# A change to a kernel

A Trainium2 kernel in raw Bass for eight cores. Each change is traced through the code before it is run; then its result is given, and at the end why.

## The inputs

From the reference program:

~~~python
D_MODEL = 2048
BATCH = 8
SEQ = 2048
DEPTH = 1
CHUNK = 64
SUB_CHUNK = 16
N_SUB = CHUNK // SUB_CHUNK
A_HEADS = 8
A_HEAD_DIM = 128
A_WIDTH = A_HEADS * A_HEAD_DIM
B_HEADS = 4
B_KEY_DIM = 128
B_VAL_DIM = 256
B_KEY_WIDTH = B_HEADS * B_KEY_DIM
B_VAL_WIDTH = B_HEADS * B_VAL_DIM
GK_RANK = 16
GATE_LOGIT_NORMALIZER = 16.0
IN_WIDTH = 4 * A_WIDTH + 2 * B_KEY_WIDTH + 2 * B_VAL_WIDTH + GK_RANK + 2 * D_MODEL
FFN_HIDDEN = -(-(8 * D_MODEL) // (3 * 256)) * 256
N_MOD = 6
EPS = 1e-6
kernel_name = "hgrn2_gla_parallel_hybrid_adaln"
def setup_inputs(seed: int = 0) -> dict:
    key = jax.random.key(seed)
    ks = jax.random.split(key, 20)
    D, L = D_MODEL, DEPTH
    def nrm(k, shape, s):
        return jax.random.normal(k, shape, jnp.float32) * s
    return {
        "x": nrm(ks[0], (BATCH, SEQ, D), 1.0),
        "c": nrm(ks[1], (BATCH, D), 1.0),
        "w_ada": nrm(ks[2], (L, D, N_MOD * D), 0.5 * D ** -0.5),
        "b_ada": nrm(ks[3], (L, N_MOD * D), 0.01),
        "norm1_w": 1.0 + nrm(ks[4], (L, D), 0.02),
        "w_in": nrm(ks[5], (L, D, IN_WIDTH), D ** -0.5),
        "w_gk2": nrm(ks[6], (L, GK_RANK, B_KEY_WIDTH), GK_RANK ** -0.5),
        "b_gk2": nrm(ks[7], (L, B_KEY_WIDTH), 0.01),
        "lb_param": nrm(ks[8], (L + 1, A_WIDTH), 0.5),
        "a_norm_w": 1.0 + nrm(ks[9], (L, A_HEAD_DIM), 0.02),
        "b_norm_w": 1.0 + nrm(ks[10], (L, B_VAL_DIM), 0.02),
        "w_up_a": nrm(ks[11], (L, A_WIDTH, D), A_WIDTH ** -0.5),
        "w_up_b": nrm(ks[12], (L, B_VAL_WIDTH, D), B_VAL_WIDTH ** -0.5),
        "w_o": nrm(ks[13], (L, D, D), D ** -0.5),
        "norm2_w": 1.0 + nrm(ks[14], (L, D), 0.02),
        "w_ffn_in": nrm(ks[15], (L, D, 2 * FFN_HIDDEN), D ** -0.5),
        "w_ffn_out": nrm(ks[16], (L, FFN_HIDDEN, D), FFN_HIDDEN ** -0.5),
        "final_norm_w": 1.0 + nrm(ks[17], (D,), 0.02),
    }
~~~

## The kernel

This version passes the check below. Parts that the changes do not touch are left out, as marked.

~~~python
import numpy as np
import concourse.bass as bass
import concourse.mybir as mybir
from concourse.bass_utils import run_bass_kernel_spmd
from contextlib import ExitStack
F32 = mybir.dt.float32
BF16 = mybir.dt.bfloat16
AF = mybir.ActivationFunctionType
ALU = mybir.AluOpType
D = 2048
T = 2048
ST = 1024
NST = T // ST
EPS = 1e-6
KB = 1024
# ... lines 16 to 25 left out
SM_CT = 167
NSM = 183
HEADS = [('B', 0), ('A', 0), ('A', 1), ('B', 1), ('A', 2), ('A', 3), ('B', 2), ('A', 4), ('A', 5), ('B', 3), ('A', 6), ('A', 7)]
NSTEP = {'A': 8, 'B': 12, 'C': 8}
TAIL = {
    'A': [['T1'], ['A0', 'KV0'], ['A1'], ['O00', 'KV1'], ['N0'], ['O10'], ['N1'], []],
    'B': [['A0', 'KV0'], ['A1'], ['O00'], ['O01', 'KV1'], ['N0'], ['O10'], ['O11'], ['N1']],
}
# ... lines 34 to 40 stand in the diff
    steps, n = {}, 0
    for at, parts in counts:
        mine = steps.setdefault(at, [])
        for _ in range(parts):
            if n % 4 == 0 and n > 0:
                mine.append(('turn', blk + n // 4 - 1))
            mine.append(('part', blk + n // 4, n % 4))
            n += 1
# ... lines 49 to 56 left out
FINAL = [5, 6, 7, 4, 0, 1, 2, 3, 8, 9, 10, 11, 12, 13, 14, 15]
# ... lines 58 to 60 left out
class Count:
# ... lines 62 to 66 left out
    def up(self, key=None, by=1):
        self.n += by
        if key is not None:
            self.marks[key] = self.n
        return by
    def at(self, key):
        return self.marks.get(key, 1) if Count.counting else self.marks[key]
# ... lines 74 to 77 left out
        self.at = {}
class NoIns:
    def then_inc(self, sem, by=1):
        return self
class NoEngine:
    def wait_ge(self, sem, value):
        return None
# ... lines 85 to 88 left out
    def activation(self, *a, **k):
        return NoIns()
# ... lines 91 to 102 left out
    def dma_start(self, *a, **k):
        return NoIns()
def build_nc():
    nc = bass.Bass("TRN2", target_bir_lowering=False, dynamic_dma_scratch_size=4096)
    def din(name, shape):
        return nc.dram_tensor(name, list(shape), F32, kind="ExternalInput").ap()
# ... lines 109 to 121 left out
    outT = nc.dram_tensor("outT", [16, 128, T], F32, kind="ExternalOutput").ap()
    es = ExitStack()
    with es:
        R1b = es.enter_context(nc.sbuf_tensor("R1", [128, 64 * KB // 4], F32))
# ... lines 126 to 128 left out
        PBb = es.enter_context(nc.psum_tensor("PB", [128, 4096], F32))
# ... lines 130 to 139 left out
        def H(t, hf):
            return t[:, hf * 512:hf * 512 + 512]
        def part_of(t, n):
            lo, width = PARTS[n]
            return t[:, lo:lo + width]
# ... lines 145 to 174 left out
        xres = [r23(58 * KB + fc * 4096, 1024, F32) if fc < 8 else r1(32 * KB + (fc - 8) * 4096, 1024, F32) for fc in range(16)]
# ... lines 176 to 190 left out
        rsG = F5
# ... lines 192 to 218 left out
        class SevenLong:
            def __init__(self, kh, keeps):
# ... lines 221 to 232 left out
                B = {name: (lambda k, n, lo=lo, hf=hf: chunks(lo + k, n, hf))
# ... lines 234 to 278 left out
        def bank(b):
            return PBb[:, b * 512:(b + 1) * 512]
        pt_bf = PBb[:, 2048:2560].bitcast(BF16)
        pq = PBb[:, 2048:3072]
        pr = PBb[:, 3072:4096]
        B_T, B_A, B_S, B_O = 4, 5, 6, 7
        def sem(name):
            return Count(es.enter_context(nc.semaphore(name)), name)
        full_pd = [sem(f"product_full_{i}") for i in range(2)]
# ... lines 288 to 294 left out
        act_norm = sem("norm_root_done")
# ... lines 296 to 304 left out
        dve_y = sem("mixer_output_written")
        dve_mg = sem("merged_written")
        dve_res = sem("normed_residual_written")
        dve_out = sem("output_scaled")
        product7 = sem("part_product_done")
        act_seven = sem("part_read_by_scalar")
        dve_seven = sem("part_read_by_vector")
# ... lines 312 to 317 left out
        osem = [es.enter_context(nc.semaphore(f"output_stored_{i}")) for i in range(16)]
        csem = {k: es.enter_context(nc.semaphore(f"constant_landed_{k}")) for k in ('cm', 'm2', 'ident', 'smalls', 'wgk2', 'wgkl', 'm128', *EARLY)}
        pd = Uses()
# ... lines 321 to 334 left out
        def pair_of(u):
            return (u % 4) // 2
# ... lines 337 to 347 left out
        def pd_ap(key, n=512):
            c = (spare[key] if key in spare else pd.at[key] % 4) * 512
            return PBb[:, c:c + n]
        def wait_product(e, key):
            if key in spare:
                e.wait_ge(full[spare[key]].h, banks[spare[key]].at[key])
            else:
                u = pd.at[key]
                e.wait_ge(full_pd[pair_of(u)].h, level(u))
        def wait_evicted(e, key):
            if key in spare:
                wait_bank_read(e, spare[key], key)
            else:
                u = pd.at[key]
                e.wait_ge(free_pd[pair_of(u)].h, level(u))
# ... lines 363 to 378 left out
        def slot_ap(key, n, dt=BF16):
# ... lines 380 to 387 left out
        def wait_pair_free(e, u):
            wait_left(e, pair_of(u))
            if u >= 4 and u % 2 == 0:
                e.wait_ge(free_pd[pair_of(u)].h, 2 * (u // 4))
        def pe_half(e, key, wkey, chunks, hf, each=None, width=128):
# ... lines 393 to 403 left out
            ins.then_inc(full_pd[p].h, full_pd[p].up(key))
        def pe_seven(e, key, prev, w1, w2, X, read_c, t1):
# ... lines 406 to 422 left out
            else:
                e.wait_ge(act_seven.h, act_seven.at((prev, 'c11')))
                e.wait_ge(dve_seven.h, dve_seven.at((prev, 'u2')))
# ... lines 426 to 441 left out
            e.wait_ge(dve_seven.h, dve_seven.at((key, 'u3')))
# ... lines 443 to 445 left out
            e.wait_ge(dve_seven.h, dve_seven.at((key, 'c22')))
# ... lines 447 to 459 left out
        def pe_squares(e, src, acc, key, first, last, halves=(0, 1)):
# ... lines 461 to 509 left out
        def pe_front(e, s, i, slot):
# ... lines 511 to 513 left out
            if kind == 'B' and slot == 2:
                for f in range(2):
# ... lines 516 to 520 left out
                    e.matmul(bank(u % 4), wgk2[:, h * 128:(h + 1) * 128], gkl[:, f * 512:f * 512 + 512],
                             start=True, stop=True).then_inc(full_pd[p].h, full_pd[p].up(('gk2', s, i, f)))
# ... lines 523 to 527 left out
        def pe_values(e, s, i, part):
# ... lines 529 to 539 left out
            ins.then_inc(full_pd[p].h, full_pd[p].up(key))
# ... lines 541 to 546 left out
        def pe_step(e, s, i, step):
# ... lines 548 to 554 left out
            elif step in ('T1', 'K'):
                if i == 0 and s > 0:
                    e.wait_ge(act_norm.h, act_norm.at(('rsG', s - 1)))
# ... lines 558 to 573 left out
            elif step[:2] == 'KV':
# ... lines 575 to 577 left out
                wait_bank_free(e, B_S)
# ... lines 579 to 671 left out
        def pe_ada_steps(e, steps):
            for step in steps:
                blk = step[1]
                if step[0] == 'turn':
                    bank_use(B_O, ('turn', blk))
                    wait_bank_free(e, B_O)
                    wait_bank_read(e, B_S, ('ada', blk))
                    pe_ada_turn(e, blk, bank(B_O), full[B_O], ('turn', blk))
                else:
                    kq = step[2]
                    if kq == 0:
                        bank_use(B_S, ('ada', blk))
                        wait_bank_free(e, B_S)
                    pe_ada_part(e, blk, kq, B_S * 512, full[B_S], ('ada', blk))
        def act_ada_steps(e, steps):
            for step in steps:
                if step[0] == 'turn':
                    blk = step[1]
                    e.wait_ge(full[B_S].h, full[B_S].at(('ada', blk)))
                    e.activation(out=row_of(blk), in_=bank(B_S), func=AF.Copy).then_inc(free[B_S].h, free[B_S].up())
# ... lines 692 to 701 left out
        def load_ada_steps(e, steps):
            for step in steps:
                if step[0] == 'part':
                    _, blk, kq = step
# ... lines 706 to 717 left out
        def pe_seven_add(e, X, key, two_ago, first):
# ... lines 719 to 726 left out
            def two_ago_read(name):
                if two_ago is not None:
                    e.wait_ge(dve_seven.h, dve_seven.at((two_ago, name)))
# ... lines 730 to 743 left out
            e.wait_ge(dve_seven.h, dve_seven.at((key, 'x12a')))
# ... lines 745 to 747 left out
            e.wait_ge(dve_seven.h, dve_seven.at((key, 'x22b')))
# ... lines 749 to 787 left out
        def wait_banks_67(e):
            e.wait_ge(free[B_S].h, banks[B_S].n)
            e.wait_ge(free[B_O].h, banks[B_O].n)
        def pe_ffn(e, s, before):
# ... lines 792 to 829 left out
            if s + 1 < NST:
# ... lines 831 to 836 left out
        def plain_quarter(s, q):
            return q == 3 and s + 1 < NST
        def pe_hidden(e, s, q, hf):
            def chunk(kc):
# ... lines 841 to 843 left out
                else:
                    e.wait_ge(dve_seven.h, dve_seven.at((('f', s, jj), ('c21', 'out2')[hf])))
            return chunk
        def pe_fo_plain(e, s, q):
            rows = actT[0:GROUP[q]]
            for fc in range(16):
                for hf in range(2):
                    pe_half(e, ('fo', s, q, fc, hf), ('fo', s, q, fc), rows, hf, each=pe_hidden(e, s, q, hf) if fc == 0 else None)
                if fc == 1:
                    e.wait_ge(act_norm.h, act_norm.at(('rsD', s, 1)))
# ... lines 854 to 856 left out
        def pe_fo_two(e, s, q):
# ... lines 858 to 864 left out
            p = pair_of(u[0])
            for hf in (1, 0):
                for kc, row in enumerate(rows):
                    ins = e.matmul(bank(u[hf] % 4), w[:, kc * 128:(kc + 1) * 128], H(row, hf), start=kc == 0, stop=kc == len(rows) - 1)
                ins.then_inc(full_pd[p].h, full_pd[p].up(('fo', s, q, 1, hf)))
        def pe_fo_pair(e, s, q, n, extra):
            key = ('fo7', s, q, 2 + 2 * n)
# ... lines 872 to 874 left out
            pe_seven_add(e, seven_l[q], key, ('fo7', s, q, 2 * n - 2) if n > 1 else None, n == 0)
        def pairs_left(keys):
            first = (pd.n % 4) // 2
            odd = keys[-1] if len(keys) % 2 == 0 else keys[-2]
            left[first] = [(dve_seven, (odd, 'x12b'))]
            left[1 - first] = [(dve_seven, (odd, 'x21')), (dve_seven, (keys[-1], 'x21'))]
        def pe_fo(e, s, q):
            pe_fo_two(e, s, q)
            e.wait_ge(act_norm.h, act_norm.at(('rsD', s, 1)))
            for n in range(7):
                pe_fo_pair(e, s, q, n, (4, 5))
            pairs_left([('fo7', s, q, 2 + 2 * n) for n in range(7)])
        def pe_fo_squares(e, s, before):
# ... lines 888 to 909 stand in the diff
                    before = [(fc, part)]
            pe_fo_squares(e, s, before)
        def pe_fo_part(e, s, fc, part):
            key = ('fo', s, 3, fc, part)
            u = pd_use(key)
            p = pair_of(u)
            wait_pair_free(e, u)
            wait_loaded(e, ('fo', s, 3, fc))
            w = slot_ap(('fo', s, 3, fc), 2048)
            rows = actT[0:GROUP[3]]
            for kc, row in enumerate(rows):
                ins = e.matmul(pd_ap(key, PARTS[part][1]), w[:, kc * 128:(kc + 1) * 128], part_of(row, part), start=kc == 0, stop=kc == len(rows) - 1)
            ins.then_inc(full_pd[p].h, full_pd[p].up(key))
        def tensor_program(e):
            e.wait_ge(dve_small.h, dve_small.at('ones'))
            e.wait_ge(act_small.h, act_small.at('cond'))
            def turn(n):
# ... lines 927 to 929 left out
                wait_bank_read(e, B_S, ('ada', blk))
                pe_ada_turn(e, blk, bank(B_O), full[B_O], ('turn', blk))
            def add_chunks(g):
                for part in range(4):
# ... lines 934 to 949 left out
                    if g == 3:
                        done = full_pd[pair_of(pd.at[key])]
                        ins.then_inc(done.h, done.up(key))
                for hf in range(2):
                    key = ('k', 0, 0, hf)
                    if g == 0:
                        e.wait_ge(csem['k'], 16)
                        spare_use(B_T + hf, key)
                        e.wait_ge(act_norm.h, act_norm.at(('rsA',)))
# ... lines 959 to 962 left out
            for n, blk in enumerate(OPEN):
                bank_use(B_S, ('ada', blk))
                wait_bank_free(e, B_S)
                for kq in range(4):
                    pe_ada_part(e, blk, kq, B_S * 512, full[B_S], ('ada', blk))
# ... lines 968 to 982 left out
        def act_rsqrt(e, dst, src, n, key):
            e.activation(out=dst, in_=src, func=AF.Ln, bias=EPS, scale=1.0 / n).then_inc(act_norm.h, act_norm.up())
            e.wait_ge(act_norm.h, act_norm.n)
            e.activation(out=dst, in_=dst, func=AF.Exp, scale=-0.5).then_inc(act_norm.h, act_norm.up(key))
# ... lines 987 to 989 left out
        def act_front_part(e, s, i, slot):
# ... lines 991 to 993 left out
            if kind == 'A':
                if slot < 2:
                    if slot == 0:
# ... lines 997 to 999 left out
                        elif s > 0:
                            e.wait_ge(dve_out.h, dve_out.at(('out', s - 1, 15)))
# ... lines 1002 to 1012 left out
                if slot in (4, 5):
                    if slot == 4 and i == 1 and s > 0:
                        for k in range(8):
                            e.wait_ge(osem[k], 16 * s)
# ... lines 1017 to 1062 left out
        def act_gk_low(e, s):
# ... lines 1064 to 1070 left out
            e.activation(out=gkl, in_=pd_ap(key, 1024), func=AF.Copy).then_inc(read_of(key).h, read_of(key).up(by=2))
        def act_step(e, s, i, step):
            S = set_of(i)
            dv, ne, C, nch = geom(i)
            if step in ('V0', 'V1', 'T1', 'K'):
# ... lines 1076 to 1078 left out
                e.activation(out=dst, in_=pt_bf, func=AF.Copy).then_inc(free[B_T].h, free[B_T].up())
            elif step[0] == 'O':
# ... lines 1081 to 1089 left out
                e.activation(out=o_sb[ec if ne > 1 else hf], in_=bank(B_A), func=AF.Copy).then_inc(act_tail.h, act_tail.up(('o', s, i, hf, ec)))
                e.activation(out=S.SQ[ec], in_=bank(B_A), func=AF.Square).then_inc(free[B_A].h, free[B_A].up())
            elif step[0] == 'N':
# ... lines 1093 to 1099 left out
                e.activation(out=rstd_t, in_=bank(nb), func=AF.Ln, bias=EPS, scale=1.0 / dv).then_inc(free[nb].h, free[nb].up())
# ... lines 1101 to 1115 left out
        def act_row_pd(e, blk):
# ... lines 1117 to 1119 left out
            e.activation(out=row_of(blk), in_=PBb[:, c:c + 512], func=AF.Copy).then_inc(read_of(key).h, read_of(key).up())
        def act_merge(e, s):
# ... lines 1122 to 1132 left out
            def gates7(fc):
                X, key = seven_m, ('m', s, fc)
                if fc > 3:
                    e.wait_ge(dve_seven.h, dve_seven.at((('m', s, fc - 2), 'c12')))
# ... lines 1137 to 1143 left out
                e.wait_ge(dve_seven.h, dve_seven.at((key, 'c22')))
                e.activation(out=plain('mb', 1, fc), in_=X.U3, func=AF.Sigmoid).then_inc(act_seven.h, act_seven.up((key, 'c22')))
                e.wait_ge(dve_seven.h, dve_seven.at((key, 'c21')))
                e.activation(out=plain('mb', 0, fc), in_=seven_bank(key, 2), func=AF.Sigmoid).then_inc(act_seven.h, act_seven.up((key, 'c21')))
                e.wait_ge(dve_seven.h, dve_seven.at((key, 'c12')))
# ... lines 1149 to 1161 left out
        def act_p1(e, key, dst):
            e.wait_ge(product7.h, product7.at((key, 'P1')))
            e.activation(out=dst, in_=seven_bank(key, 0), func=AF.Copy).then_inc(act_seven.h, act_seven.up((key, 'p1')))
        def act_out(e, s):
            def square(fc):
# ... lines 1167 to 1169 left out
                e.activation(out=sqD[fc % 2], in_=xres[fc], func=AF.Square).then_inc(act_sq.h, act_sq.up(('o', s, fc, 1)))
            for n, fc in enumerate(OUT7):
                key = ('o7', s, fc)
                A, _, B = (bank(b) for b in out_set.get(key, (0, 0, 0)))
# ... lines 1174 to 1177 left out
                e.activation(out=B, in_=A, func=AF.Copy).then_inc(act_seven.h, act_seven.up((key, 'seed')))
# ... lines 1179 to 1183 left out
            for hf in range(2):
                for fc in range(OUT_LAST, 16):
# ... lines 1186 to 1188 left out
                    e.activation(out=H(sqD[fc % 2], hf), in_=H(xres[fc], hf), func=AF.Square).then_inc(act_sq.h, act_sq.up(('o', s, fc, hf)))
                    if hf == 1:
                        act_norm2(e, s, 0, NORM2[fc - OUT_LAST])
        def out_written(e, s, fc, hf):
            if 2 <= fc < OUT_LAST:
                key = ('o7', s, fc // 2 * 2)
                e.wait_ge(dve_seven.h, dve_seven.at((key, 'x12b' if fc % 2 == 0 else 'x21')))
# ... lines 1196 to 1209 left out
        def act_ffn(e, s):
# ... lines 1211 to 1227 left out
            def gate7(jj):
# ... lines 1229 to 1231 left out
                elif jj > 4:
                    e.wait_ge(dve_seven.h, dve_seven.at((('f', s, jj - 2), 'out2')))
                act_p1(e, key, X.U2[jj % 2])
                e.wait_ge(product7.h, product7.at((key, 'P2')))
                if jj > 3:
                    e.wait_ge(dve_seven.h, dve_seven.at((('f', s, jj - 1), 'c21')))
                e.activation(out=sgA, in_=seven_bank(key, 0), func=AF.Silu).then_inc(act_seven.h, act_seven.up((key, 'c11')))
                e.wait_ge(dve_seven.h, dve_seven.at((key, 'c12')))
                e.activation(out=X.U2[jj % 2], in_=seven_bank(key, 3), func=AF.Silu).then_inc(act_seven.h, act_seven.up((key, 'c12')))
            one = iter(range(17)) if s + 1 < NST else iter(())
            two = iter(range(17, 33)) if s + 1 < NST else iter(())
            def ahead(parts):
                for k in parts:
# ... lines 1245 to 1247 left out
                    elif k == 16:
                        e.wait_ge(pe_sq.h, pe_sq.at(('n', 15)))
                        act_rsqrt(e, pr, pr, D, ('rsN', s + 1))
# ... lines 1251 to 1256 left out
            for q in range(4):
# ... lines 1258 to 1263 left out
                if plain_quarter(s, q):
                    for fc in range(16):
# ... lines 1266 to 1269 left out
                        e.activation(out=sqG[fc % 2], in_=xres[fc], func=AF.Square).then_inc(act_sq.h, act_sq.up(('g', s, fc)))
# ... lines 1271 to 1275 left out
            if s + 1 < NST:
                act_gk_low(e, s + 1)
                e.wait_ge(pe_sq.h, pe_sq.at(('g', s, 15)))
                act_rsqrt(e, rsG, pq, D, ('rsG', s))
        def wait_seed(e, n, plain, pairs):
            if n < 2:
                wait_evicted(e, (*plain, n, 1))
            else:
                e.wait_ge(dve_seven.h, dve_seven.at(((pairs, *plain[1:], 2 * n - 2 if n > 2 else 4), 'x21')))
        def act_fo_seed(e, s, q, n):
            key = ('fo7', s, q, 2 + 2 * n)
            A, _, B = (bank(b) for b in out_set.get(key, (0, 0, 0)))
            wait_seed(e, n, ('fo', s, q), 'fo7')
            e.wait_ge(product7.h, product7.at((key, 'P1')))
            e.activation(out=B, in_=A, func=AF.Copy).then_inc(act_seven.h, act_seven.up((key, 'seed')))
        def act_fo_last(e, s):
            def square(fc):
                if fc >= 2:
# ... lines 1294 to 1300 stand in the diff
                square(2 * n if n > 0 else 1)
                if n > 0:
# ... lines 1303 to 1324 stand in the diff
                e.wait_ge(dve_seven.h, dve_seven.at((key, 'x12b' if fc % 2 == 0 else 'x21')))
            else:
                wait_evicted(e, ('fo', s, 3, fc, 1 if fc < 2 else part))
        def scalar_program(e):
            e.wait_ge(csem['smalls'], 16)
            e.wait_ge(dve_small.h, dve_small.at('ones'))
            e.activation(out=condw.rearrange("p (k w) -> p k w", w=32)[:, :, 0:1], in_=sm(SM_CT, 16).rearrange("p (k o) -> p k o", o=1),
                         func=AF.Silu).then_inc(act_small.h, act_small.up('cond'))
# ... lines 1333 to 1341 left out
            def row(n):
                blk = OPEN[n]
                e.wait_ge(full[B_S].h, full[B_S].at(('ada', blk)))
                e.activation(out=row_of(blk), in_=bank(B_S), func=AF.Copy).then_inc(free[B_S].h, free[B_S].up())
# ... lines 1346 to 1353 left out
            act_rsqrt(e, rsA, pq, D, ('rsA',))
# ... lines 1355 to 1363 left out
            for s in range(NST):
# ... lines 1365 to 1370 left out
        def dve_turn(e, blk, src, rd):
            e.tensor_tensor(out=mod[:, 4 * blk:4 * blk + 4], in0=src, in1=sm(SM_BADA + 4 * blk, 4), op=ALU.add).then_inc(rd.h, rd.up())
        def dve_turn_pd(e, blk):
            key = ('turn', blk)
            wait_product(e, key)
            c = (pd.at[key] % 4) * 512
# ... lines 1377 to 1442 left out
        def dve_step(e, s, i, step):
            S = set_of(i)
            dv, ne, C, nch = geom(i)
            if step[0] == 'A':
                hf = int(step[1])
                e.wait_ge(full[B_A].h, full[B_A].at((step, s, i)))
                e.tensor_tensor(out=mask_buf(i, hf), in0=bank(B_A), in1=m2 if C == 64 else m128, op=ALU.mult).then_inc(free[B_A].h, free[B_A].up())
            elif step[:2] == 'KV':
# ... lines 1451 to 1461 left out
                for ci in range(nch):
# ... lines 1463 to 1465 left out
                    ins = e.scalar_tensor_tensor(out=state(ci + 1), in0=state(ci), scalar=col(S.ebl, c), in1=bank(bk)[:, sl * dv:(sl + 1) * dv],
# ... lines 1467 to 1492 left out
        def dve_whole(e, s, fc):
            if fc == FINAL[0]:
                e.wait_ge(act_norm.h, act_norm.at(('rsG', s)))
            wait_evicted(e, ('fo', s, 3, fc, 1))
            e.scalar_tensor_tensor(out=xres[fc], in0=xres[fc], scalar=sm(SM_NF + fc), in1=rsG, op0=ALU.mult, op1=ALU.mult).then_inc(
                dve_out.h, dve_out.up(('out', s, fc)))
        def dve_heads(e, s):
            blk = 8
            due = []
# ... lines 1502 to 1509 stand in the diff
                        for fc in [next(ends) for _ in range(FINISH[slot])]:
                            dve_whole(e, s - 1, fc)
                    while due:
                        dve_norm(e, s, *due.pop(0))
                    if i > 0:
                        for step in TAIL[HEADS[i - 1][0]][slot] if slot < 8 else ():
                            dve_step(e, s, i - 1, step)
                            if step[0] == 'N':
                                due.append((i - 1, int(step[1])))
                    if s == 0 and (i, slot - 1) in ADA_AT:
                        dve_turn_pd(e, blk)
                        blk += 1
# ... lines 1522 to 1541 left out
        def dve_u2(e, key, X, n):
            e.wait_ge(act_seven.h, act_seven.at((key, 'p1')))
            e.wait_ge(product7.h, product7.at((key, 'P6')))
            e.tensor_tensor(out=X.U2[n % 2], in0=seven_bank(key, 1), in1=X.U2[n % 2], op=ALU.add).then_inc(dve_seven.h, dve_seven.up((key, 'u2')))
        def dve_u3(e, key, X, n):
            e.wait_ge(product7.h, product7.at((key, 'P7')))
            dve_self(e, dve_seven)
            e.tensor_tensor(out=X.U3, in0=seven_bank(key, 2), in1=X.U2[n % 2], op=ALU.add).then_inc(dve_seven.h, dve_seven.up((key, 'u3')))
        def dve_c22(e, key, X):
            e.wait_ge(product7.h, product7.at((key, 'P5')))
            e.wait_ge(dve_seven.h, dve_seven.at((key, 'u3')))
            e.tensor_tensor(out=X.U3, in0=seven_bank(key, 3), in1=X.U3, op=ALU.add).then_inc(dve_seven.h, dve_seven.up((key, 'c22')))
        def dve_c21(e, key, X, n, mark):
            e.wait_ge(product7.h, product7.at((key, 'P4')))
            e.tensor_tensor(out=seven_bank(key, 2), in0=seven_bank(key, 2), in1=X.U2[n % 2], op=ALU.add).then_inc(dve_seven.h, dve_seven.up((key, mark)))
        def dve_c12(e, key, X, n):
            e.wait_ge(product7.h, product7.at((key, 'P3')))
            e.tensor_tensor(out=seven_bank(key, 3), in0=seven_bank(key, 3), in1=X.U2[n % 2], op=ALU.add).then_inc(dve_seven.h, dve_seven.up((key, 'c12')))
# ... lines 1560 to 1576 left out
        def dve_merge(e, s):
            due = []
            for slot in range(8):
                while due:
                    dve_norm(e, s, *due.pop(0))
# ... lines 1582 to 1585 left out
            def up(name, fc):
                for hf in range(2):
                    dst = H(Fw[2 * (fc % 3) + (name == 'ub')], hf)
                    if fc < 2:
                        wait_evicted(e, ('mb' if name == 'ub' else 'ma', s, fc, 1))
                    else:
                        e.wait_ge(act_seven.h, act_seven.at((('m', s, fc), 'c12')))
                    key = (name, s, fc, hf)
                    e.wait_ge(full[4 + hf].h, full[4 + hf].at(key))
                    e.tensor_tensor(out=dst, in0=bank(4 + hf), in1=dst, op=ALU.mult).then_inc(free[4 + hf].h, free[4 + hf].up())
# ... lines 1596 to 1631 left out
        def dve_out_part(e, s, fc, hf):
            gt = col(mod, 32 + fc)
            if fc < 2:
# ... lines 1635 to 1637 left out
                e.scalar_tensor_tensor(out=xres[fc], in0=pd_ap(key, 1024), scalar=gt, in1=xres[fc], op0=ALU.mult, op1=ALU.add).then_inc(
                    read_of(key).h, read_of(key).up(by=2))
            else:
# ... lines 1641 to 1643 left out
                e.scalar_tensor_tensor(out=H(xres[fc], hf), in0=pd_ap(key), scalar=gt, in1=H(xres[fc], hf), op0=ALU.mult, op1=ALU.add).then_inc(
# ... lines 1645 to 1657 left out
        def dve_seven_add(e, X, key, nxt, gate, wait_x, between=None):
            fc = key[-1]
            A, Dd, B = (bank(b) for b in out_set.get(key, (0, 0, 0)))
            def add(name, part, out, f, hf, after=None):
                e.wait_ge(product7.h, product7.at((key, part)))
                if after is None:
                    wait_x(f)
                else:
                    e.wait_ge(dve_seven.h, dve_seven.at((key, after)))
                e.scalar_tensor_tensor(out=H(xres[f], hf), in0=out, scalar=col(mod, gate + f), in1=H(xres[f], hf), op0=ALU.mult, op1=ALU.add).then_inc(
                    dve_seven.h, dve_seven.up((key, name)))
            def sums(key, *names):
# ... lines 1670 to 1674 left out
            sums(key, 'S4')
# ... lines 1676 to 1678 left out
            if between is not None:
                between()
            add('x22b', 'P7', B, fc + 1, 1, 'x22a')
            if nxt is not None:
                sums(nxt, 'S3', 'S1')
            add('x12b', 'P3', Dd, fc, 1, 'x12a')
            if nxt is not None:
                sums(nxt, 'S2')
            add('x21', 'P4', B, fc + 1, 0)
        def dve_fo(e, s, q):
            X, first = seven_l[q], ('fo7', s, q, 2)
# ... lines 1690 to 1694 left out
            def whole(fc):
# ... lines 1696 to 1698 left out
                e.scalar_tensor_tensor(out=xres[fc], in0=pd_ap(key, 1024), scalar=col(mod, 80 + fc), in1=xres[fc], op0=ALU.mult, op1=ALU.add).then_inc(
                    read_of(key).h, read_of(key).up(by=2))
            e.wait_ge(dve_seven.h, dve_seven.n)
# ... lines 1702 to 1708 left out
            dve_s(e, first, *weights_of(first), X, 'S2')
            make('T4')
            last = 7 if q < 3 else (FO_LAST - 2) // 2
            for n in range(last):
                key = ('fo7', s, q, 2 + 2 * n)
                nxt = ('fo7', s, q, 4 + 2 * n) if n + 1 < last else ('f', s, G0[q + 1]) if q < 3 else None
                dve_seven_add(e, X, key, nxt, 80, lambda f: dve_gated(e, s, q, f), (lambda: whole(1)) if n == 0 else None)
        def dve_gated(e, s, q, fc):
# ... lines 1717 to 1732 stand in the diff
                e.wait_ge(act_norm.h, act_norm.at(('rsG', s, part)))
            fo_written(e, s, fc, part)
            e.scalar_tensor_tensor(out=part_of(xres[fc], part), in0=part_of(xres[fc], part), scalar=sm(SM_NF + fc), in1=part_of(rsG, part),
                                   op0=ALU.mult, op1=ALU.mult).then_inc(dve_out.h, dve_out.up(('out', s, fc, part)))
        def dve_norm2(e, s, hf, n):
            for _ in range(n):
                k = norm2_at.get(('dve', s, hf), 0)
                norm2_at[('dve', s, hf)] = k + 1
                if 1 <= k <= 16:
                    c = k - 1
                    if c == 0:
                        e.wait_ge(act_norm.h, act_norm.at(('rsD', s, hf)))
# ... lines 1745 to 1747 left out
                    e.tensor_tensor(out=tmE[c % 4], in0=H(xres[c], hf), in1=H(rsD, hf), op=ALU.mult).then_inc(dve_res.h, dve_res.up(('tm', s, hf, c)))
        def dve_ffn(e, s):
            def times(j, hf=None):
                if hf is None:
# ... lines 1752 to 1762 left out
            def sums(jj, *names):
# ... lines 1764 to 1767 left out
            def out2(jj):
                key = ('f', s, jj)
                e.wait_ge(act_seven.h, act_seven.at((key, 'c12')))
                e.wait_ge(dve_seven.h, dve_seven.at((key, 'c22')))
                e.tensor_tensor(out=H(actT[local(jj)], 1), in0=X.U3, in1=X.U2[jj % 2], op=ALU.mult).then_inc(dve_seven.h, dve_seven.up((key, 'out2')))
            def pair7(jj, begins, ends):
# ... lines 1774 to 1777 left out
                sums(jj, 'S4')
                dve_u3(e, key, X, jj)
                if not ends:
                    sums(jj + 1, 'S3', 'S1')
                dve_c22(e, key, X)
                if not ends:
                    sums(jj + 1, 'S2')
                dve_c21(e, key, X, jj, 'c21 sum')
                e.wait_ge(act_seven.h, act_seven.at((key, 'c11')))
                e.wait_ge(dve_seven.h, dve_seven.n)
                e.tensor_tensor(out=H(actT[local(jj)], 0), in0=seven_bank(key, 2), in1=sgA, op=ALU.mult).then_inc(dve_seven.h, dve_seven.up((key, 'c21')))
# ... lines 1789 to 1811 left out
            def ahead():
                for c in pull:
                    if c == 0:
                        e.wait_ge(act_norm.h, act_norm.at(('rsN', s + 1)))
# ... lines 1816 to 1819 left out
            for q in range(4):
# ... lines 1821 to 1824 left out
                if plain_quarter(s, q):
                    for fc in range(16):
# ... lines 1827 to 1829 left out
                        e.scalar_tensor_tensor(out=xres[fc], in0=pd_ap(key, 1024), scalar=col(mod, 80 + fc), in1=xres[fc], op0=ALU.mult, op1=ALU.add).then_inc(
# ... lines 1831 to 1835 left out
        def vector_program(e):
# ... lines 1837 to 1852 left out
            for g in range(4):
                if g == 0:
                    e.wait_ge(act_norm.h, act_norm.at(('rsA',)))
# ... lines 1856 to 1889 left out
        def load(e, key, src, n, sem_, last, dt=BF16):
            i = ring.take(key)
            if ring.user[i] is not None:
                c, k = ring.user[i]
                e.wait_ge(c.h, c.at(k))
            e.dma_start(out=slot_ap(key, n, dt), in_=src).then_inc(wsem[i], 16)
            ring.user[i] = (sem_, last)
# ... lines 1897 to 1900 left out
        def load_tile(e, key, src, n=2048):
            last = (*key, 1)
            load(e, key, src, n, full_pd[pair_of(pd.at[last])], last)
        def load_ada(e, blk, sem_, key):
            for kq in range(4):
                load(e, ('ada', blk, kq), w_ada_d[blk * 4 + kq], 2048, pe_ada if kq < 3 else sem_, ('ada', blk, kq) if kq < 3 else key)
        def gpsimd_program(e):
# ... lines 1908 to 1916 left out
            for s in range(NST):
                blk = 8
                for i, (kind, h) in enumerate(HEADS):
# ... lines 1920 to 1923 left out
                    for n, (name, at) in enumerate(tiles):
                        if s == 0 and i == 0 and name in EARLY:
                            continue
                        if kind == 'B' and name in ('v0', 'v1'):
                            last = ('vt', s, i, 3)
                            load(e, (name, s, i), w_in_d[at], 2048, full_pd[pair_of(pd.at[last])], last)
                        else:
                            load_tile(e, (name, s, i), w_in_d[at])
                        if s == 0 and (i, 2 * n) in ADA_AT:
                            load_ada(e, blk, full_pd[pair_of(pd.at[('ada', blk)])], ('ada', blk))
# ... lines 1934 to 1950 left out
                for fc in range(16):
                    if 2 <= fc < OUT_LAST:
                        load(e, ('o', s, fc), w_o_d[fc], 2048, product7, (('o7', s, fc // 2 * 2), 'P4'))
                    else:
                        load_tile(e, ('o', s, fc), w_o_d[fc])
                one = iter(range(17)) if s + 1 < NST else iter(())
                two = iter(range(17, 33)) if s + 1 < NST else iter(())
                def ahead(parts):
                    for k in parts:
                        if k < 16:
                            load(e, ('x', s + 1, 0, k), xT[k, :, (s + 1) * ST:(s + 2) * ST], 1024, pe_sq, ('n', k), F32)
                        elif k > 16:
                            c = k - 17
                            load(e, ('x', s + 1, 1, c), xT[c, :, (s + 1) * ST:(s + 2) * ST], 1024, act_h, ('h', s + 1, c), F32)
# ... lines 1965 to 1967 left out
                for q in range(4):
                    for j in range(3 if q == 0 else 0, GROUP[q]):
                        jj = G0[q] + j
                        if q > 0 and j == 2:
                            for i in range(FEW, NSLOT):
                                ring.user[i] = (product7, (('fo7', s, q - 1, 14), 'P4'))
# ... lines 1974 to 1979 left out
                            ahead(one)
                        elif q == 0 and s == 0:
                            load_ada_steps(e, ADA_FFN.get(jj, ()))
                    for fc in range(16):
                        if q == 3 and fc == FO_LAST + 4 and not plain_quarter(s, q):
                            for i in range(FEW, NSLOT):
                                ring.user[i] = (product7, (('fo7', s, q, FO_LAST - 2), 'P4'))
                            ring.size, ring.next = NSLOT, FEW
# ... lines 1988 to 1994 stand in the diff
                            load(e, key, src, n, full_pd[pair_of(pd.at[(*key, 0)])], (*key, 0))
                        else:
                            load(e, key, src, n, product7, (('fo7', s, q, fc // 2 * 2), 'P4'))
                        if plain_quarter(s, q):
                            ahead(two)
        def sync_program(e):
            e.dma_start(out=cm, in_=cst_d[:, 640:1152]).then_inc(csem['cm'], 16)
            e.dma_start(out=smalls, in_=smalls_d[:, :]).then_inc(csem['smalls'], 16)
# ... lines 2003 to 2005 left out
            for s in range(NST):
                tok = slice(s * ST, (s + 1) * ST)
                e.wait_ge(product7.h, product7.at((('m', s, 15), 'P3')))
                for fc in range(8):
                    e.dma_start(out=xres[fc], in_=xT[fc, :, tok]).then_inc(xsem[fc], 16)
                for fc in range(8, 16):
                    if fc == 8:
                        e.wait_ge(full[5].h, full[5].at(('ua', s, 15, 1)))
                    e.dma_start(out=xres[fc], in_=xT[fc, :, tok]).then_inc(xsem[fc], 16)
                if s + 1 < NST:
                    for fc in FINAL:
                        e.wait_ge(dve_out.h, dve_out.at(('out', s, fc)))
                        e.dma_start(out=outT[fc, :, tok], in_=xres[fc]).then_inc(osem[fc], 16)
                else:
                    for part, (lo, width) in enumerate(PARTS):
                        for fc in range(16):
# ... lines 2022 to 2028 stand in the diff
            pd.n = 0
            ring.clear()
            for b in banks.values():
                b.n = 0
            norm2_at.clear()
            spare.clear()
            left.clear()
# ... lines 2036 to 2116 left out
~~~

## The check

Each version is built for the chip and then run in the instruction-level simulator with its race detector on. The run must end, and the outputs must be finite and agree with the reference within bounds. A version can fail by a data race, a semaphore race, a deadlock, NaN or inf, wrong values, a read of memory that it has not written, or a refusal by the build. The simulator fills memory that was never written with NaN and refuses most reads of bytes that still belong to an earlier tile.

## Change 1, to the kernel above

~~~diff
--- before.py
+++ after.py
@@ -34,7 +34,7 @@
 OUT7 = [2, 4, 6, 8]
 OUT_LAST = 10
 FO_LAST = 8
-PARTS = [(0, 512), (512, 256), (768, 256)]
+PARTS = [(0, 512), (512, 512)]
 NORM2 = [1, 3, 3, 3, 4, 4]
 ADA_AT = [(1, 4), (2, 4), (3, 8), (4, 4), (5, 4), (6, 8), (7, 4), (8, 4), (9, 8), (10, 4)]
 def ada_steps(blk, counts):
@@ -888,22 +888,20 @@
             for fc, part in before:
                 key = ('g', s, fc, 1 if part is None else part)
                 e.wait_ge(act_sq.h, act_sq.at(key))
-                if part == 2 and fc == FO_LAST:
-                    e.wait_ge(act_norm.h, act_norm.at(('sums', s)))
                 sq = sqG[fc % 2]
-                for out, src in [(H(pq, hf), H(sq, hf)) for hf in range(2)] if part is None else [(sums_of(part), part_of(sq, part))]:
+                for out, src in [(H(pq, hf), H(sq, hf)) for hf in range(2)] if part is None else [(part_of(pq, part), part_of(sq, part))]:
                     ins = e.matmul(out, ones, src, start=fc == 0, stop=True, skip_group_check=fc > 0)
                 ins.then_inc(pe_sq.h, pe_sq.up(key))
         def pe_fo_last(e, s):
             pe_fo_two(e, s, 3)
             wait_banks_67(e)
             before = [(0, None), (1, None)]
-            for n in range(3):
+            for n in range((FO_LAST - 2) // 2):
                 pe_fo_pair(e, s, 3, n, (6, 7))
                 pe_fo_squares(e, s, before)
                 before = [(2 + 2 * n, None), (3 + 2 * n, None)]
-            pairs_left([('fo7', s, 3, 2 + 2 * n) for n in range(3)])
-            for part in range(3):
+            pairs_left([('fo7', s, 3, 2 + 2 * n) for n in range((FO_LAST - 2) // 2)])
+            for part in range(len(PARTS)):
                 for fc in range(FO_LAST, 16):
                     pe_fo_part(e, s, fc, part)
                     pe_fo_squares(e, s, before)
@@ -1294,7 +1292,7 @@
                     e.wait_ge(pe_sq.h, pe_sq.at(('g', s, fc - 2, 1)))
                 fo_written(e, s, fc, 1)
                 e.activation(out=sqG[fc % 2], in_=xres[fc], func=AF.Square).then_inc(act_sq.h, act_sq.up(('g', s, fc, 1)))
-            for n in range(3):
+            for n in range((FO_LAST - 2) // 2):
                 if n == 0:
                     square(0)
                 act_fo_seed(e, s, 3, n)
@@ -1303,22 +1301,17 @@
                     square(2 * n + 1)
             square(FO_LAST - 2)
             square(FO_LAST - 1)
-            for part in range(3):
+            for part in range(len(PARTS)):
                 for fc in range(FO_LAST, 16):
                     e.wait_ge(pe_sq.h, pe_sq.at(('g', s, fc - 2, part if fc >= FO_LAST + 2 else 1)))
                     wait_evicted(e, ('fo', s, 3, fc, part))
                     e.activation(out=part_of(sqG[fc % 2], part), in_=part_of(xres[fc], part), func=AF.Square).then_inc(act_sq.h, act_sq.up(('g', s, fc, part)))
                     if part > 0 and fc == FO_LAST:
                         act_root(e, s, part - 1)
-                    if part == 0 and fc == FO_LAST + 2:
-                        e.wait_ge(dve_seven.h, dve_seven.at((('fo7', s, 3, FO_LAST - 2), 'x21')))
-                        e.activation(out=sums_of(2), in_=part_of(pq, 2), func=AF.Copy).then_inc(act_norm.h, act_norm.up(('sums', s)))
-            act_root(e, s, 2)
-        def sums_of(part):
-            return part_of(pq, part) if part < 2 else bank(B_S)[:, 0:PARTS[2][1]]
+            act_root(e, s, 1)
         def act_root(e, s, part):
             e.wait_ge(pe_sq.h, pe_sq.at(('g', s, 15, part)))
-            act_rsqrt(e, part_of(rsG, part), sums_of(part), D, ('rsG', s, part))
+            act_rsqrt(e, part_of(rsG, part), part_of(pq, part), D, ('rsG', s, part))
         def fo_written(e, s, fc, part):
             if 2 <= fc < FO_LAST:
                 key = ('fo7', s, 3, fc // 2 * 2)
@@ -1502,8 +1495,8 @@
             ends = iter(FINAL)
             for i, (kind, h) in enumerate(HEADS):
                 for slot in range(NSTEP[kind]):
-                    if s > 0 and i == 1 and slot in (0, 4):
-                        for k in FINAL[0:4] if slot == 0 else FINAL[4:16]:
+                    if s > 0 and i == 1 and slot in (0, 4, 6):
+                        for k in FINAL[0:4] if slot == 0 else FINAL[4:8] if slot == 4 else FINAL[8:16]:
                             e.wait_ge(osem[k], 16 * s)
                     dve_front_part(e, s, i, slot)
                     if s > 0 and i == 0:
@@ -1717,16 +1710,17 @@
             if s == 0 and q == 0 and fc % 4 == 0:
                 wait_bank_read(e, B_O, ('turn', 20 + fc // 4))
         def dve_fo_last(e, s):
-            due = [(fc, part) for part in range(3) for fc in range(16)]
-            for part in range(3):
+            due = [(fc, 0) for fc in range(16)]
+            for part in range(len(PARTS)):
                 for fc in range(FO_LAST, 16):
                     key = ('fo', s, 3, fc, part)
                     wait_product(e, key)
                     e.scalar_tensor_tensor(out=part_of(xres[fc], part), in0=pd_ap(key, PARTS[part][1]), scalar=col(mod, 80 + fc), in1=part_of(xres[fc], part),
                                            op0=ALU.mult, op1=ALU.add).then_inc(read_of(key).h, read_of(key).up())
                     if part > 0 and FO_LAST + 2 <= fc < 15:
-                        dve_finish(e, s, *due.pop(0))
-            for fc, part in due:
+                        for _ in range(min(2, len(due))):
+                            dve_finish(e, s, *due.pop(0))
+            for fc, part in due + [(fc, 1) for fc in range(16)]:
                 dve_finish(e, s, fc, part)
         def dve_finish(e, s, fc, part):
             if fc == 0:
@@ -1988,7 +1982,7 @@
                         key = ('fo', s, q, fc)
                         src, n = w_fo_d[fc, :, G0[q] * 128:(G0[q] + GROUP[q]) * 128], GROUP[q] * 128
                         if q == 3 and fc >= FO_LAST and not plain_quarter(s, q):
-                            load(e, key, src, n, full_pd[pair_of(pd.at[(*key, 2)])], (*key, 2))
+                            load(e, key, src, n, full_pd[pair_of(pd.at[(*key, 1)])], (*key, 1))
                         elif plain_quarter(s, q) or fc == 0:
                             load_tile(e, key, src, n)
                         elif fc == 1:
@@ -2022,7 +2016,7 @@
                             e.wait_ge(dve_out.h, dve_out.at(('out', s, fc, part)))
                             e.dma_start(out=outT[fc, :, s * ST + lo:s * ST + lo + width], in_=part_of(xres[fc], part)).then_inc(osem[fc], 16)
             for fc in range(16):
-                e.wait_ge(osem[fc], 16 * (NST + 2))
+                e.wait_ge(osem[fc], 16 * (NST + 1))
         def programs(pe, act, dve, pool, sp):
             for c in every:
                 c.n = 0
~~~

### Trace

1. Hunks in order.
 - `PARTS` goes from three parts (512, 256, 256) to two (512, 512).
 - `pe_fo_squares` loses the `('sums', s)` wait and writes `part_of(pq, part)`. Ranges become `(FO_LAST - 2) // 2` = 3 and `len(PARTS)` = 2.
 - `act_fo_last` loses the Copy of sums into bank 6 and the function `sums_of`. The last call is `act_root(e, s, 1)`, and the roots read `part_of(pq, part)`.
 - `dve_heads` waits on `osem` at slots 0, 4 and 6 of i = 1, and chunks `FINAL[8:16]` move from slot 4 to slot 6.
 - `dve_fo_last` finishes part 0 two at a time, then part 1.
 - The weight load's last use becomes `(*key, 1)`.
 - The final `osem` wait becomes `16 * (NST + 1)`.

2. Sums and banks. `pq` is columns 2048:3072, banks 4 and 5. Part 0 is exactly bank 4 and part 1 exactly bank 5. Chunks 0 to 7 write both halves (`part is None`), with `start` only at fc 0. Chunks 8 to 15 then add part 0 to bank 4 and later part 1 to bank 5. Is root 0 reading bank 4 while TensorE writes it? `act_root` waits `pe_sq.at(('g', s, 15, 0))`, and every later square goes to bank 5. The Trainium skill's page on PSUM makes a shared bank and quadrant the collision, and these banks differ. Root 1 waits for `('g', s, 15, 1)`, the last square. Bank 6 was used for part 2 because two parts shared bank 5; that need is gone. No printed wait still names `('sums', s)`.

3. Square buffers. fc 8 part 0 waits for `('g', s, 6, 1)`, the key used by the whole square of chunk 6. fc 10 part 0 waits for `('g', s, 8, 0)`. fc 8 part 1 waits for `('g', s, 6, 1)` again, and its columns 512:1024 of `sqG[0]` were last read by chunk 6. fc 15 part 1 waits for `('g', s, 13, 1)`. All these keys are produced.

4. Could root 0 deadlock against the finishing? ScalarE issues square (8, 1), then waits for PE square (15, 0). PE issues that square after `pe_fo_part(8, 1)`, since `before = [(15, 0)]`, and it needs only `act_sq` (15, 0), already issued. VectorE evicts (8, 1), (9, 1) and (10, 1) before its first `dve_finish(0, 0)`, which waits for `('rsG', s, 0)`. Root 0 needs only PE square (15, 0), which comes before PE reaches (9, 1). No cycle.

5. Finishing order. Part 1 trips fc 10 to 14 pop 2 each, 10 in all, leaving 6 part-0 chunks and then 16 part-1 chunks. Every (fc, part) is marked once. `dve_finish` overwrites `xres` part 0 only after root 0, which follows all part-0 squares. Part 1 waits at fc 0 for `('rsG', s, 1)`, after all part-1 squares. Sync iterates `enumerate(PARTS)` with the same keys.

6. Product slots. A part is 512 columns, exactly one bank, so `pd_ap(key, 512)` fits. There are 16 uses in place of 24, an even count, each with one up of `full_pd` and one of the read counter. Weights are held until `(*key, 1)`, now the last part. The final `osem`: one whole store for s = 0 and two for s = 1 give 16 + 32 = 48 = 16 * 3. That closes.

7. The moved `osem` waits. In s = 1, `FINAL[8:16]` is chunks 8 to 15. Their buffers are `r1(32 * KB + (fc - 8) * 4096, ...)`, R1 from 32 to 64 KB. Sync stores them from there with `then_inc(osem[fc], 16)`. Does VectorE write that region at i = 1 before slot 6?

8. What lives there during the heads? The load of `xres` 8 to 15 in the same s is held by `full[5].at(('ua', s, 15, 1))`, the last up product of branch A, while `xres` 0 to 7 wait only for `('m', s, 15)` P3. So the upper R1 holds something the up products still read: the mixer outputs. They come to 16 rows of 1024 tokens; at bf16, 2 KB each, they fill 32 KB, the size of the region. Chunks 0 to 7 are reloaded without a wait on any up product, which speaks against B's outputs being there. The declaration of the output rows is left out, so this placement is an inference.

9. When is the first mixer output written? At i = 1 the tail belongs to `HEADS[0]` = ('B', 0). `TAIL['B'][4]` is `['N0']`. At slot 4 VectorE appends (0, 0) to `due`; at slot 5 `while due: dve_norm(e, s, *due.pop(0))` runs. The new wait for chunks 8 to 15 stands at slot 6, after that. Before the change, the slot 4 wait covered all twelve remaining chunks and stood ahead of it.

10. Does anything else order the stores before slot 5? ScalarE at i = 1 slot 4 waits `for k in range(8)`, chunks 0 to 7 only. VectorE's own `dve_out` marks show that the data was scaled, not that the DMA has read it. By the Trainium skill's DMA page, the ordering available is the full completion count. The body of `dve_norm` is left out; the printed lines show no other wait on `osem[8..15]` before slot 6.

11. Chunks 4 to 7 (slot 0) and 0 to 3 (slot 4) keep their old places. Only the second half of R1 is exposed.

12. Weighing. The two-part rewrite of the last quarter closes in banks, keys and counts. The one serious fault is the wait at slot 6: if head B0's first output goes to R1 above 32 KB, its write at slot 5 is unordered with the stores of chunks 8 to 15, whatever the timing. The forecast is a data race, tempered by the unprinted address of the outputs.

Verdict before the run: it fails with a data race (chance of passing: 39 in 100).

### Result

The version failed with a data race.

~~~text
RaceCondition: Single-core race (core 0)
WRITE(R1) without proper synchronization with prior op READ(R1) that updates output_stored_12 to 16, but this WRITE only waited on output_stored_12 >= 0. The prior op is SDMA packets on HWDGE queue of SP (qSPDynamicHW) engines 0,1,2,3,4,5,6,7,8,9,10,11,12,13,14,15 (#39 on engine 0).
Prior Instruction I-33931 :  SP DMACopy out=[dt.float32@outT_set+3145728:[[2048, 128], [1, 1024]]] in=[dt.float32@R1_set+12288:[[16384, 128], [1, 1024]]] queue=qSPDynamicHW mode=Copy oob_is_err=True cce_op=AluOpType.bypass single_packet=False ant_dge_precooked=True  update:S[output_stored_12]+=16
Current Instruction I-28735 : DVE TensorScalarPtr out=[dt.bfloat16@R1_set+24576:[[32768, 128], [1, 512]]] in=[dt.float32@R23_set+7424:[[24064, 128], [1, 512]], dt.float32@CS_set+1057:[[5376, 128], [1, 1]], dt.bfloat16@R23_set+5120:[[48128, 128], [1, 512]]] op0=AluOpType.mult reverse0=False op1=AluOpType.mult reverse1=False apply_transpose=False is_tensor_scalar_addr=False is_scalar_tensor_tensor=True is_tensor_tensor_scan=False negate_second_output=False  update:S[mixer_output_written]++1
~~~

## Trying a fix

Step 9 found it. `output_stored_12` guards chunk 12, float32 offset 12288, 48 KB; the `mixer_output_written` write at bf16 offset 24576 hits 48 KB too. A repair must wait before slot 5's `dve_norm`; slot 5 does so and keeps the split.

~~~diff
--- before.py
+++ after.py
@@ -1496,5 +1496,5 @@
             for i, (kind, h) in enumerate(HEADS):
                 for slot in range(NSTEP[kind]):
-                    if s > 0 and i == 1 and slot in (0, 4, 6):
+                    if s > 0 and i == 1 and slot in (0, 4, 5):
                         for k in FINAL[0:4] if slot == 0 else FINAL[4:8] if slot == 4 else FINAL[8:16]:
                             e.wait_ge(osem[k], 16 * s)
~~~

At slot 5 all eight waits on chunks 8 to 15 precede `while due`, so the first output write follows the full store counts. The values stay 16 * s, and the stores need only earlier `dve_out` marks, so no cycle appears. The remaining risk is a left-out slot 4 access to upper R1, or a fault in the two-part last quarter that the race hid. Both look unlikely. Chance of passing: 88 in 100.

The patched version passed the check.

The run confirms that the race on R1 is gone and that no second fault shows in the check; the patched version was not run on a chip. The patch cures the fault. It gives up one of the two slots by which the change had delayed the waits on chunks 8 to 15. The old place at slot 4 would also do. A line directly ahead of `while due:` would stand behind `dve_front_part`, whose body is left out, so the printed code does not show that place to be safe. No hunk was tested alone.

## Why change 1 failed

The rule is the Trainium skill's DMA page: of a DMA's semaphore counts only the full one tells that it is done, so here VectorE may not rewrite bytes that a store still reads before it. The older kernel was protected by its slot 4 wait over `FINAL[4:16]`, one slot ahead of the first output write. A chip is exposed as well: a late store could send mixer bytes into `outT` for the first half of the tokens (not run).

The trace in hindsight. The forecast was right. Step 9 decided it, and step 10 closed the alternatives, since ScalarE waits only for `range(8)`. Steps 8 and 12 rested on a guess, because the declaration of the output rows is left out. The message and the patched run settle it: the reported output write begins at the first byte of chunk 12, 48 KB into R1, and only B0's first output is written between the new slot 5 wait and the slot 6 wait. Step 10's left-out body of `dve_norm` is settled too, as the message shows no effective wait on that store. The recounts hold: 10 popped and 6 left, 16 uses in place of 24, and 48 for the last `osem` value. The patched version keeps all of that two-part rewrite, and it passed.

To carry over. When a wait that guards a buffer's reuse moves to a later slot, list every write into those bytes between the old slot and the new one, including writes that a deferred list such as `due` issues one slot after they are queued.
